# A change to a kernel

A Trainium2 kernel in raw Bass. Each change is traced through the code before it is run; then its result is given, and at the end why.

## The inputs

From the reference program:

~~~python
D_MODEL = 1024
BATCH = 1
SEQ = 512
DEPTH = 1
SSM_EXPAND = 2
SSM_D_INNER = SSM_EXPAND * D_MODEL
SSM_HEAD_DIM = 64
SSM_N_HEADS = SSM_D_INNER // SSM_HEAD_DIM
SSM_N_GROUPS = 4
SSM_D_STATE = 128
SSM_CONV = 4
SSM_CHUNK = 128
SSM_CONV_DIM = SSM_D_INNER + 2 * SSM_N_GROUPS * SSM_D_STATE
ATT_HEAD_DIM = 128
ATT_HEADS_PER_GROUP = 4
ATT_PATTERNS = ((128, 1), (512, 4), (2048, 16))
ATT_N_HEADS = ATT_HEADS_PER_GROUP * len(ATT_PATTERNS)
ATT_QKV_DIM = 3 * ATT_N_HEADS * ATT_HEAD_DIM
ATT_OUT_DIM = ATT_HEADS_PER_GROUP * ATT_HEAD_DIM
ATT_BLOCK = 128
ROPE_THETA = 10000.0
N_BRANCH = 2
D_FF = -(-8 * D_MODEL // (3 * 256)) * 256
IN_PROJ_SIZES = (SSM_D_INNER, SSM_CONV_DIM, SSM_N_HEADS, ATT_QKV_DIM, N_BRANCH * D_MODEL)
IN_PROJ_DIM = sum(IN_PROJ_SIZES)
EPS = 1e-6
DEPTH_2 = 2
N_A_LAYERS = DEPTH_2 // 2
N_B_LAYERS = DEPTH_2 - N_A_LAYERS
A_HEADS = 8
A_HEAD_DIM = D_MODEL // A_HEADS // 2
B_HEADS = 16
B_HEAD_DIM = D_MODEL // B_HEADS
D_FF_2 = 2816
def setup_inputs(seed=0):
    out = dict(first_inputs(seed))
    for name, value in second_inputs(seed + 1).items():
        if name != "x":
            out[name + "_2"] = value
    return out
def setup_inputs(seed=0):
    import zlib
    import numpy as np
    out = dict(_drawn_inputs(seed))
    spreads = {}
    factors = {'b_gate': 8.0,
     'conv_b': 3.439,
     'a_lam_q1_2': 3.432,
     'a_lam_k1_2': 2.911,
     'b_f_2': 21.8,
     'b_norm_pre_2': 4.758}
    for name, (base, spread) in spreads.items():
        noise = np.random.default_rng([zlib.crc32(name.encode()), seed]).standard_normal(out[name].shape)
        drawn = base * np.exp(spread * noise) if base else spread * noise
        out[name] = __import__('jax').numpy.asarray(drawn.astype(out[name].dtype))
    for name, factor in factors.items():
        out[name] = (out[name] * factor).astype(out[name].dtype)
    return out
~~~

## The kernel

This version passes the check below. Parts that the changes do not touch are left out, as marked.

~~~python
import math
from contextlib import ExitStack
import numpy as np
import concourse.bass as bass
from concourse import mybir
F32 = mybir.dt.float32
F32R = mybir.dt.float32r
BF16 = mybir.dt.bfloat16
ACT = mybir.ActivationFunctionType
ALU = mybir.AluOpType
AX = mybir.AxisListType
P = 128
S = 512
NB = S // P
D = 1024
DC = D // P
PANEL = 256
# ... lines 18 to 24 left out
DI, HD, NG, NS, KCONV = 2048, 64, 4, 128, 4
NH = DI // HD
HG = NH // NG
GW = DI // NG
# ... lines 29 to 38 left out
BH = 16
# ... lines 40 to 64 left out
STREAM += [("gates", 8, K1024), ("ao", 4, K512), ("mix", 4, K1024), ("ffn1", 2 * FP, K1024), ("down1", 4, K2816)]
STREAM += [((n, j), 1, K1024) for j in range(PAIRS) for n in ("q2", "k2", "v2")]
STREAM += [("awo", 4, K1024), (("fin", 0), 2 * FP, K1024), (("fout", 0), 4, K2816)]
STREAM += [(k, 1, K1024) for k in (("k3", 0), "f", ("v3", 0), ("q3", 0))]
STREAM += [((n, j), 1, K1024) for j in range(1, PAIRS) for n in ("q3", "k3", "v3")]
STREAM += [("bwo", 4, K1024), (("fin", 1), 2 * FP, K1024), (("fout", 1), 4, K2816)]
PAN, SLB, SPLIT, NPAN = {}, {}, {}, {}
_p = _s = 0
for _k, _n, _c in STREAM:
    PAN[_k], SLB[_k], SPLIT[_k], NPAN[_k] = _p, _s, _c, _n
# ... lines 75 to 77 left out
TWINS = {(a, 0): b for a, b in (("C", ("C", 1)), ("ffn1", ("ffn1", 1)), (("q2", 0), (("k2", 0), 0)), ("awo", ("awo", 1)),
                                (("fin", 0), (("fin", 0), 1)), (("k3", 0), ("f", 0)), ("bwo", ("bwo", 1)), (("fin", 1), (("fin", 1), 1)))}
SECOND = {b: a for a, b in TWINS.items()}
def slab_no(key, panel, k):
    if (key, panel) in TWINS:
        return SLB[key] + 2 * k
    if (key, panel) in SECOND:
# ... lines 85 to 89 left out
for _g in range(NG):
    _u = 4 * _g
    _z, _so, _xs = ("z", _g), ("so", _g - 1), ("xs", _g + 1)
    SCAN += [("mm", _z, 0)] + [("Cp", _u - 2)] * (_g > 0) + [("xt", _u + 2), ("xt", _u + 3), ("G", _g), ("A", _u)]
    SCAN += [("N", _u - 1)] * (_g > 0) + [("epi", _z, 0), ("mm", _z, 1)] + [("Cp", _u - 1)] * (_g > 0) + [("A", _u + 1), ("epi", _z, 1)]
    for _h in range(4):
        if _g:
            SCAN.append(("mm", _so, _h))
        SCAN += ([("Bp", _u)], [("A", _u + 2), ("N", _u)], [("Bp", _u + 1)], [("Cp", _u), ("A", _u + 3), ("N", _u + 1)])[_h]
        if _g:
            SCAN.append(("epi", _so, _h))
    if _g < NG - 1:
        SCAN += [("mm", _xs, 0), ("Cp", _u + 1), ("Bp", _u + 2), ("epi", _xs, 0)]
        SCAN += [("mm", _xs, 1), ("xt", _u + 4), ("xt", _u + 5), ("N", _u + 2), ("Bp", _u + 3), ("epi", _xs, 1)]
# ... lines 104 to 108 left out
USE0 = {t: n for n, t in enumerate([("xt", 0), ("xt", 1)] + [t for t in SCAN if t[0] in ("xt", "Cp")])}
# ... lines 110 to 119 left out
for _u in range(16):
    YSTEPS.append(YSTEPS[-1] + (3 if _u % NB == 0 else 5))
STSTEPS = [0]
for _u in range(16):
    STSTEPS.append(STSTEPS[-1] + (1, 2, 2, 0)[_u % NB])
ATT1 = []
_fill = [("slab", k, 0, h) for k in QKV1(1) for h in range(4)], [("slab", "gates", n, h) for n in range(8) for h in range(4)]
for _j in range(2):
    slots = 0
    for _u in range(8 * _j, 8 * _j + 8):
# ... lines 130 to 144 stand in the diff
    SQUARES0[_k] = DC * len(SQUARES0)
    ADDED0[_k] = SQUARES0[_k] - max(len(ADDED0) - 2, 0)
def w1(qb):
    return (qb + 1) * P, P if qb == 0 else 2 * P
def nblk(qb):
    return 2 * (qb + 1) + (1 if qb == 0 else 2)
TB, TA, TV = [0], [0], [0]
for _u in range(16):
    _n = -(-nblk(_u % 4) // 4)
    TB.append(TB[-1] + _n)
    TA.append(TA[-1] + (_n + 1) // 2)
    TV.append(TV[-1] + _n // 2)
def order2(names):
    project = "awo" if names[0] == "q2" else "bwo"
    out = [("S", 0), ("S", 1), ("M", 0), ("D", 0)]
    late = []
    for j in range(PAIRS):
# ... lines 162 to 166 left out
        for u in range(8 * j, 8 * j + 8):
            if u < 31:
                out.append(("M", u + 1))
            out += [("W", u - 1)] * (u > 0 and names[0] == "q3") + [("T", u)]
            if u < 30:
                out.append(("S", u + 2))
            out += [("W", u - 1)] * (u > 0 and names[0] != "q3")
            if u < 31:
                out.append(("D", u + 1))
            out += late
            late = []
            done = (u - 5) // NB
            if u % NB == 1 and u > NB and names[0] == "q2":
                out.append(("Y", done))
            for part in ("V", "X"):
                if part == "X" and u % NB == 2 and u > NB:
                    out.append(("X", done))
                if fill and (j < PAIRS - 1 or part == "X"):
                    t = fill.pop(0)
                    out += [t] * (t is not None)
                    if t is not None and t[1] != project and t[3] == len(K1024) - 1:
                        late = [("epi", t[1], t[2])]
                if part == "V":
                    out.append(("V", u))
            if u in range(24, 31):
                out.append(("O", u - 24))
    return out + [("W", 31)] + [("Y", 7)] * (names[0] == "q2") + [("X", 7), ("O", 7)]
WEIGHTS = ["w_in", "w_ssm_out", "w_att_out", "w_mix_out", "w_ffn_gate", "w_ffn_up", "w_ffn_down", "a_w_qkv_2", "a_w_o_2", "w_kvf_2",
           "b_w_q_2", "b_w_o_2", "ffn_w_in_2_0", "ffn_w_in_2_1", "ffn_w_out_2_0", "ffn_w_out_2_1"]
def build(nc, I, out):
    ctx = ExitStack()
    with ctx:
# ... lines 199 to 211 left out
        TOP = nc.sbuf_usable_end // 64 * 64
# ... lines 213 to 226 left out
        rstd_bc = r.put("rstd_bc", [P, S])
# ... lines 228 to 239 left out
        XT_AT = TOP - 16 * KB
        XT = Region(XT_AT, TOP).put("XT", [P, DC, S])
# ... lines 242 to 271 left out
        gain = r.put("gain", [P, 2, GW])
# ... lines 273 to 309 left out
        fu = r.put("fu", [P, 4, S + 2])
        facc = r.put("facc", [P, 4, S])
# ... lines 312 to 315 left out
        opB_hi = r.put("opB_hi", [P, DC, S], F32R)
        opB_lo = r.put("opB_lo", [P, DC, S], F32R)
        tbias = Region(A0, A0 + 16 * KB).put("tbias", [P, H2, S])
        q2 = [r.put(f"q2_{j}", [P, 2, S]) for j in range(2)]
        k2 = [r.put(f"k2_{j}", [P, 2, S]) for j in range(2)]
        v2 = [r.put(f"v2_{j}", [P, NB, PANEL]) for j in range(2)]
# ... lines 322 to 332 left out
        fx, fa, fe, fr, fz, fz2, fq = [r.put(n, [P, NB, BH]) for n in ("fx", "fa", "fe", "fr", "fz", "fz2", "fq")]
        fc, f_rows = r.put("fc", [BH, S]), r.put("f_rows", [BH, S])
        PS = ctx.enter_context(nc.psum_tensor("PS", [P, 4, S], F32))
        AUX = ctx.enter_context(nc.psum_tensor("AUX", [P, 4, S], F32))
# ... lines 337 to 343 left out
        evicted = sem("evicted")
# ... lines 345 to 347 left out
        next_sq, next_sum, first_scaled = sem("next_sq"), sem("next_sum"), sem("first_scaled")
# ... lines 349 to 366 left out
        fgate, fprod, hid_high, hid_ready = (sem(n) for n in ("fgate", "fprod", "hid_high", "hid_ready"))
# ... lines 368 to 383 left out
        def wait(eng, s, v):
            if not isinstance(v, int) or v > 0:
                eng.wait_ge(s, v)
        def source(key, panel, i):
# ... lines 388 to 391 left out
            if name in ("C", "B", "xs", "z"):
                first = {"C": DI + DI + NG * NS, "B": DI + DI, "xs": DI + GW * (a or 0), "z": GW * (a or 0)}[name]
# ... lines 394 to 417 left out
        def psum_fm(key, panel, m):
            return PS[:, 2 * ((PAN[key] + panel) % 2) + m, :]
# ... lines 420 to 427 left out
        def _(sp):
            def load_x(n):
                sp.dma_start(XT[:, 2 * n:2 * n + 2, :], xT.rearrange("(c p) t -> p c t", p=P)[:, 2 * n:2 * n + 2, :]).then_inc(x_in[n], 16)
            def fetch_slab(key, panel, k, i):
                w, c0, col, n = source(key, panel, i)
# ... lines 433 to 444 left out
            for key, n, _ in STREAM:
                first = 0
                if (key, 0) in SECOND:
                    continue
                if (key, 0) in TWINS:
# ... lines 450 to 453 left out
                    first = 2 if twin[0] == key else 1
# ... lines 455 to 457 left out
                else:
                    with sp.Fori(first // 2, n // 2) as i:
                        fetch(key, 0, i)
                        fetch(key, 1, i)
            for c in range(DC):
                sp.wait_ge(res_ready, 4 * DC + c + 1)
                sp.dma_start(out[c * P:(c + 1) * P, :], XT[:, c, :]).then_inc(stored, 16)
            sp.wait_ge(stored, 16 * DC)
        @block.gpsimd
        def _(pool):
# ... lines 468 to 477 left out
            with pool.Fori(0, SLABS // RAW - 1) as i:
# ... lines 479 to 483 left out
        def _(pe):
            def operand(key):
                name = key if isinstance(key, str) else key[0]
                return {"so": (yT_hi, yT_lo), "ao": (o1_hi, o1_lo), "mix": (mix_hi, mix_lo), "down1": (hid_hi, hid_lo),
                        "fout": (hid_hi, hid_lo), "q3": (opB_hi, opB_lo)}.get(name, (opA_hi, opA_lo))
            FIRST_USE = {"C": (op_ready, 0), "ffn1": (op_ready, 8), ("q2", 0): (op_ready, 16), "awo": (op_ready, 24),
                         ("fin", 0): (op_ready, 32), ("k3", 0): (op_ready, 40), ("q3", 0): (op_ready, 48), "bwo": (op_ready, 56),
                         ("fin", 1): (op_ready, 64), "mix": (mix_ready, 0), "down1": (hid_ready, 0),
                         ("fout", 0): (hid_ready, FT), ("fout", 1): (hid_ready, 2 * FT)}
            def chunk(key, panel, s, c, k, total):
                hi, lo = operand(key)
                wh, wl = whi[s % SPL], wlo[s % SPL]
                name = key if isinstance(key, str) else key[0]
                if name in TOKEN_MAJOR:
                    for t in range(NB):
                        xh, xl = hi[:, k, t * P:(t + 1) * P], lo[:, k, t * P:(t + 1) * P]
                        for n, (a, b) in enumerate(((xh, wh), (xl, wh), (xh, wl))):
                            last = nc.tensor.matmul(psum_tm(key, panel)[:, t, :], a, b[:, c, :], start=t % 2 == 0 and k + n == 0,
                                                    stop=k == total - 1 and n == 2, skip_group_check=True)
                    return last
                for m in range(1 if name in ("dt", "f") else 2):
                    ah, al = wh[:, c, m * P:(m + 1) * P], wl[:, c, m * P:(m + 1) * P]
                    for n, (a, b) in enumerate(((ah, hi), (ah, lo), (al, hi))):
                        last = nc.tensor.matmul(psum_fm(key, panel, m), a, b[:, k, :], start=k + n == 0, stop=k == total - 1 and n == 2)
                return last
            def twin_mm(key, norm):
                a, b = (key, 0), TWINS[key, 0]
                wait(pe, evicted, 2 * (PAN[a[0]] + 1) - 2)
                wait(pe, evicted, 2 * PAN[key])
                total = sum(SPLIT[key])
                ready, base = FIRST_USE[key]
                order = [(t, c) for c in range(total - 2) for t in (a, b)] + [(a, total - 2), (a, total - 1), (b, total - 2), (b, total - 1)]
                for t, c in order:
                    s = slab_no(*t, c // SLAB)
                    if c % SLAB == 0:
                        pe.wait_ge(slab_split, s + 1)
                    if t == a:
                        pe.wait_ge(ready, base + c + 1)
# ... lines 522 to 528 stand in the diff
                hi, lo = operand(key)
                p = PAN[key] + panel
                nk = len(SPLIT[key])
                s = place(key, panel, k, i)
                if k == 0:
                    wait(pe, evicted, 2 * (p + 2 * i) - 2)
# ... lines 535 to 541 left out
                total = sum(SPLIT[key])
                for c in range(SPLIT[key][k]):
# ... lines 544 to 546 left out
                    last = chunk(key, panel, s, c, c0 + c, total)
# ... lines 548 to 551 left out
            LAST_FOUR = 4
            def last_panel(key):
                panel, nk = 3, len(SPLIT[key])
                hi, lo = operand(key)
                first = nk - LAST_FOUR
                for k in range(first):
                    slab(key, panel, k)
                if first == 0:
                    wait(pe, evicted, 2 * (PAN[key] + panel) - 2)
                for m in range(2):
                    for k in range(first, nk):
# ... lines 563 to 565 left out
                        for c in range(SLAB):
                            ah, al = whi[s % SPL][:, c, m * P:(m + 1) * P], wlo[s % SPL][:, c, m * P:(m + 1) * P]
                            n0 = SLAB * k + c
                            for n, (a, b) in enumerate(((ah, hi), (ah, lo), (al, hi))):
                                last = nc.tensor.matmul(psum_fm(key, panel, m), a, b[:, n0, :], start=n0 + n == 0,
# ... lines 571 to 575 left out
            def sum_squares(k):
                if k == 0:
                    pe.wait_ge(first_in, 16 * N_FIRST)
                if k in NEXT:
                    pe.wait_ge(next_sum, NEXT.index(k) + 1)
                else:
                    pe.wait_ge(acc_ready, ADDED0[k] + (DC - 1 if k in BRANCHES else DC))
                for t in range(NB):
                    last = nc.tensor.matmul(AUX[:, 3, t:t + 1], acc[:, t * P:(t + 1) * P], ones[:, 0:1], start=t == 0, stop=k not in BRANCHES,
                                            skip_group_check=True)
                if k in BRANCHES:
# ... lines 587 to 604 left out
            def factors_between(k, key, panel):
                slab(key, panel, 0)
                sum_squares(k)
                slab(key, panel, 1)
                spread(k)
# ... lines 610 to 623 stand in the diff
                if h == 0:
                    pe.wait_ge(relw_ready, 3)
                    pe.wait_ge(bc_ready, 1)
                if h >= 2:
                    pe.wait_ge(line_ready, 2 * (h - 1))
# ... lines 629 to 632 left out
            for _ in range(WARM_START):
                nc.tensor.matmul(AUX[:, 0, :], rstd_bc[:, 0:P], rstd_bc[:], start=True, stop=True)
# ... lines 635 to 639 left out
            def narrow_transposes(key, rows, width):
                pe.wait_ge(evicted, 2 * (PAN[key] + 1))
# ... lines 642 to 657 left out
            def bank1_free(tok):
                last = LAST1[tok]
                if last is not None and last[0] == "Bp":
                    pe.wait_ge(state_step, STSTEPS[last[1] + 1])
                elif last is not None:
# ... lines 663 to 716 left out
            for tok in ATT1:
# ... lines 718 to 736 left out
                elif kind == "T":
# ... lines 738 to 744 left out
                elif kind == "V":
                    pe.wait_ge(pT1_act, TA[u + 1])
                    wait(pe, pT1_dve, TV[u + 1])
                    if qb == 0 and hh == 0:
                        pe.wait_ge(evicted, 2 * (PAN[("v1", j, AG - 1)] + 1))
                    blocks = [(1, b) for b in range(qb + 1)] + [(2, b) for b in range(qb + 1)] + [(0, b) for b in range(max(qb - 1, 0), qb + 1)]
                    for n, (gi, b) in enumerate(blocks):
# ... lines 752 to 762 left out
            after_norm("ffn1", 1, 2 * FP)
# ... lines 764 to 767 left out
            def attention(names, fox):
                u_base = 32 * fox
                def scores(u):
                    tile, qb = u // NB, u % NB
                    j, hh = tile // 2, tile % 2
                    width, q0 = (qb + 1) * P, qb * P
                    if qb == 0 and hh == 0:
                        pe.wait_ge(evicted, 2 * (max(PAN[(names[0], j)], PAN[(names[1], j)]) + 1))
                    wait(pe, sc_ready, u_base + u)
                    for e in range(2):
                        rows = slice(64 * e, 64 * e + 64)
                        last = nc.tensor.matmul(AUX[:, e, 0:width], q2[j % 2][rows, hh, q0:q0 + P], k2[j % 2][rows, hh, 0:width],
                                                start=True, stop=True)
                    for e in range(2 * fox):
                        last = nc.tensor.matmul(AUX[:, e, q0:width], ident_bf[:], mask1[:, 2 * S + P:2 * S + 2 * P],
                                                start=False, stop=True, skip_group_check=True)
                    last.then_inc(s2_done, 1)
                tiles = 8 * fox
                for tok in order2(names):
# ... lines 787 to 791 left out
                    elif kind == "X":
                        if fox:
# ... lines 794 to 796 left out
                        for n in range(NB):
                            last = nc.tensor.transpose(AUX[:, 2 + fox, n * P:(n + 1) * P], osb2[:, u % 2, n, :], ident[:])
                        last.then_inc(ot2_done, 1)
                        tiles += 1
                    elif kind in "TV":
# ... lines 802 to 804 left out
                        if kind == "T":
                            wait(pe, oT_ready, tiles)
                            if u % (8 * (PAIRS - 1)) < 2:
                                keep_warm(WARM_UNIT, 2 + fox)
                            if fox:
# ... lines 810 to 813 left out
                            for e in range(1 + fox):
                                for b in range(qb + 1):
                                    src = sc[:, u % 2, e, b * P:(b + 1) * P] if fox else dif[:, u % 2, b * P:(b + 1) * P]
                                    last = nc.tensor.transpose(AUX[:, 2 + e, b * P:(b + 1) * P], src, ident[:])
                                last.then_inc(tr2_done, 1)
                        elif kind == "V":
                            pe.wait_ge(pT2_act, U + 1)
                            if qb == 0 and hh == 0:
                                pe.wait_ge(evicted, 2 * (PAN[(names[2], j)] + 1))
                            if fox:
                                pe.wait_ge(pT2_dve, u + 1)
                                for e in range(2):
                                    for b in range(qb + 1):
                                        last = nc.tensor.matmul(AUX[:, 2, e * 64:e * 64 + 64], pT[:, e, b, :],
                                                                v2[j % 2][:, b, hh * P + e * 64:hh * P + e * 64 + 64], start=b == 0, stop=b == qb)
                            else:
                                wait(pe, o2_read, u)
                                for b in range(qb + 1):
                                    last = nc.tensor.matmul(AUX[:, 3, 0:P], pT[:, u % 2, b, :], v2[j % 2][:, b, hh * P:(hh + 1) * P],
                                                            start=b == 0, stop=b == qb)
                            last.then_inc(pv2_done, 1)
            twin_mm(("q2", 0), 3)
            factors_between(3, ("v2", 0), 0)
            slab(("v2", 0), 0, 3)
            attention(("q2", "k2", "v2"), 0)
# ... lines 839 to 877 left out
        def _(act):
            A = nc.scalar.activation
            def col(name, n):
                return vec[:, COL[name] + n:COL[name] + n + 1] if isinstance(n, int) else vec[:, bass.ds(COL[name] + n, 1)]
# ... lines 882 to 896 left out
            def high(dst, src, gain):
                A(dst, src, ACT.Copy, scale=gain).then_inc(op_hi, 1)
            def norm(k):
                act.wait_ge(ss_done, k + 1)
                A(std[:], AUX[:, 3, 0:NB], ACT.Sqrt, bias=EPS, scale=1.0 / D).then_inc(std_ready, 1)
# ... lines 902 to 912 left out
            def conv_panel(key, panel, q0):
                for m in range(2):
                    q = q0 + m
                    act.wait_ge(evicted, 2 * (PAN[key] + panel) + m + 1)
# ... lines 917 to 919 left out
                    A(cacc[:, q % 2, :], cu[:, q % 2, KCONV - 1:KCONV - 1 + S], ACT.Identity, bias=col("conv_b", tile),
                      scale=col("conv_w", 24 * (KCONV - 1) + tile)).then_inc(conv_t0, 1)
# ... lines 922 to 934 left out
            def softplus(p, x, a0, s0, sign):
                act.wait_ge(sp_step, s0 + 1)
                A(p[0][:], x[:], ACT.Abs).then_inc(sp_act, 1)
                act.wait_ge(sp_act, a0 + 1)
                A(p[1][:], p[0][:], ACT.Exp, scale=-1.0).then_inc(sp_act, 1)
                act.wait_ge(sp_act, a0 + 2)
                A(p[0][:], x[:], ACT.Relu, scale=sign).then_inc(sp_act, 1)
# ... lines 942 to 963 left out
            def silu_gate(g, panel):
                act.wait_ge(evicted, 2 * (PAN[("z", g)] + panel) + 2)
# ... lines 966 to 1022 left out
            for tok in ATT1:
                kind, u = tok[0], tok[1]
                if kind == "epi" and tok[1] == "gates":
                    panel = tok[2]
                    for m in range(2):
                        gi, c = panel % 2, 2 * (panel // 2) + m
                        act.wait_ge(evicted, 2 * (PAN["gates"] + panel) + m + 1)
                        A(gate1[:, c, :] if gi else gtmp[:, m, :], gtmp[:, m, :], ACT.Sigmoid, bias=col("b_gate", 8 * gi + c)).then_inc(gate_sig, 1)
# ... lines 1031 to 1042 left out
                elif kind == "T":
# ... lines 1044 to 1054 left out
            for n in range(4):
                load(XT[:, 2 * n:2 * n + 2, :], xT.rearrange("(c p) t -> p c t", p=P)[:, 2 * n:2 * n + 2, :], x_in[n])
# ... lines 1057 to 1059 left out
            for c in range(DC):
                act.wait_ge(evicted, 2 * PAN["mix"] + c + 1)
                high(opA_hi[:, c, :], XT[:, c, :], col("norm_ffn", c))
                squares(XT[:, c, :], 1, c)
            norm(1)
            def ffn1_body(i):
                for m in range(2):
                    act.wait_ge(evicted, 2 * PAN["ffn1"] + 4 * i + m + 1)
                    A(fg[:, m, :], facc[:, m, :], ACT.Silu).then_inc(fgate, 1)
# ... lines 1069 to 1074 stand in the diff
                act.wait_ge(evicted, 2 * PAN["down1"] + c + 1)
                squares(XT[:, c, :], 2, c)
            norm(2)
            def prepare(k, dst, name, first, src_ready):
                for c in range(DC):
                    act.wait_ge(res_ready, src_ready + c + 1)
                    high(dst[:, c, :], XT[:, c, :], col(name, first + c))
                    A(next_squares[:, :, c], XT[:, c, :], ACT.Square).then_inc(next_sq, 1)
            def branch_squares(key, k):
                for c in range(DC - 1):
                    act.wait_ge(evicted, 2 * PAN[key] + c + 1)
                    squares(branch[:, c, :], k, c)
                act.wait_ge(slab_done, slab_end(key, 3))
                squares(PS[:, 2 * ((PAN[key] + 3) % 2) + 1, :], k, DC - 1)
                norm(k)
            def fin(l, k):
                def body(i, first):
                    n0 = 44 * l
                    for half in range(2):
                        for m in range(2):
                            j = 2 * half + m
                            act.wait_ge(evicted, 2 * PAN[("fin", l)] + 4 * i + j + 1)
                            A(facc[:, j, :], fu[:, j, 2:2 + S], ACT.Identity, bias=col("ffn_conv_b_2", 44 * l + FT * half + m + 2 * i),
                              scale=col("ffn_conv_w_2", 132 * l + 88 + FT * half + m + 2 * i)).then_inc(fconv_t0, 1)
                        if half == 0:
                            for m in range(2):
                                act.wait_ge(fconv_tap, 88 * l + 8 * i + 3 + m)
                                A(fg[:, m, :], facc[:, m, :], ACT.Gelu_apprx_tanh).then_inc(fgate, 1)
# ... lines 1103 to 1109 stand in the diff
                for tok in order2(names):
                    kind, u = tok[0], tok[1]
                    if kind in ("slab", "epi"):
                        continue
                    U = 32 * fox + u
                    tile, qb = u // NB, u % NB
                    width = (qb + 1) * P
                    if kind == "M":
                        if fox and qb == 0 and tile < 7:
# ... lines 1119 to 1125 left out
                    elif kind == "T":
                        act.wait_ge(tr2_done, 32 + 2 * u + 1 if fox else u + 1)
                        if fox:
# ... lines 1129 to 1134 left out
                    elif kind == "W" and not fox:
# ... lines 1136 to 1141 left out
                    elif kind == "X":
                        act.wait_ge(ot2_done, 8 * fox + u + 1)
                        A(oT[:, u, :], AUX[:, 2 + fox, :], ACT.Copy, scale=1.0 if fox else subg[:, 0:1]).then_inc(oT_ready, 1)
                    elif kind == "O":
                        act.wait_ge(slab_done, slab_end((names[2], PAIRS - 1), 0))
                        act.wait_ge(oT_ready, 8 * fox + u + 1)
# ... lines 1148 to 1154 left out
            act.wait_ge(evicted, 2 * PAN["down1"] + DC)
            act.wait_ge(hid_ready, FT)
            act.wait_ge(bias_out, 16)
            load(tbias[:], bass.AP(tensor=bias_dram.tensor, offset=P - 1, ap=[[LINE - 1, P], [P * LINE, H2], [1, S]]), tbias_in)
            norm(3)
            softmax_units(("q2", "k2", "v2"), 0)
            branch_squares("awo", 4)
            prepare(5, opA_hi, "ffn_norm_pre_2", 0, DC)
            norm(5)
# ... lines 1164 to 1173 stand in the diff
            load(c_dram, fc[:], c_out)
            A(ccol[:].rearrange("p t h -> p (t h)"), AUX[:, 3, 0:NB * BH], ACT.Copy).then_inc(ccol_ready, 1)
            act.wait_ge(c_out, 16)
            load_negc(0)
            softmax_units(("q3", "k3", "v3"), 1)
            branch_squares("bwo", 8)
            prepare(9, opA_hi, "ffn_norm_pre_2", 8, 3 * DC)
            norm(9)
            fin(1, 9)
            branch_squares(("fout", 1), 10)
        @block.vector
        def _(dve):
            V = nc.vector
            def col(name, n):
                return vec[:, COL[name] + n:COL[name] + n + 1] if isinstance(n, int) else vec[:, bass.ds(COL[name] + n, 1)]
            V.memset(rstd_bc[:], 1.0).then_inc(warm_ready, 1)
            dve.wait_ge(first_in, 16 * N_FIRST)
            n_op = [0]
            def low(dst, src, gain, high_part):
                n_op[0] += 1
                dve.wait_ge(op_hi, n_op[0])
                if gain is None:
                    V.tensor_tensor(dst, src, high_part.bitcast(F32), ALU.subtract).then_inc(op_ready, 1)
                else:
                    V.scalar_tensor_tensor(dst, src, gain, high_part.bitcast(F32), ALU.mult, ALU.subtract).then_inc(op_ready, 1)
# ... lines 1199 to 1206 left out
            def sum_next_squares(k):
                i = NEXT.index(k)
                dve.wait_ge(next_sq, DC * (i + 1))
                V.tensor_reduce(acc[:], next_squares[:], AX.X, ALU.add).then_inc(next_sum, 1)
            def factors_done(k):
# ... lines 1212 to 1228 stand in the diff
            def norm(k):
                factors_done(k)
                V.tensor_copy(rstd_bc[:], AUX[:, 3, :]).then_inc(bc_ready, 1)
                dve.wait_ge(bc_ready, SPREADS.index(k) + 1)
            for c in range(DC):
                dve.wait_ge(x_in[c // 2], 16)
                low(opA_lo[:, c, :], XT[:, c, :], col("norm_mix", c), opA_hi[:, c, :])
# ... lines 1236 to 1240 left out
            norm(0)
# ... lines 1242 to 1244 left out
            def done(key, panel, i=0):
                dve.wait_ge(slab_done, place(key, panel, len(SPLIT[key]) - 1, i) + 1 + 2 * len(SPLIT[key]) * i)
            def conv_panel(key, panel, q0):
                done(key, panel)
                for m in range(2):
                    wait(dve, conv_t0, q0 + m - 1)
                    wait(dve, conv_tap, 3 * q0 + m - 1 if q0 else 0)
                    V.tensor_tensor(cu[:, m, KCONV - 1:KCONV - 1 + S], psum_fm(key, panel, m), rstd_bc[:], ALU.mult).then_inc(evicted, 1)
                for j in range(KCONV - 1):
                    for m in range(2):
# ... lines 1255 to 1260 left out
                        V.scalar_tensor_tensor(cacc[:, m, :], cu[:, m, j:j + S], col("conv_w", 24 * j + tile), cacc[:, m, :],
# ... lines 1262 to 1276 left out
            V.tensor_scalar(subg[:], col("a_subln_2", 0), 1.0 - LAM0, None, ALU.mult).then_inc(lam_step, 1)
            conv_panel("B", 0, 4)
            conv_panel("B", 1, 6)
            def softplus(p, s0, a0):
                a, e, r_, z, z2, q = p
                n = [s0]
                def step(ins):
                    n[0] += 1
                    ins.then_inc(sp_step, 1)
                    dve.wait_ge(sp_step, n[0])
                dve.wait_ge(sp_act, a0 + 2)
                step(V.tensor_scalar(r_[:], e[:], 2.0, None, ALU.add))
                step(V.reciprocal(r_[:], r_[:]))
                step(V.tensor_tensor(z[:], e[:], r_[:], ALU.mult))
                step(V.tensor_tensor(z2[:], z[:], z[:], ALU.mult))
                step(V.tensor_scalar(q[:], z2[:], 1.0 / 15, None, ALU.mult))
                for k in (13, 11, 9, 7, 5, 3):
                    step(V.scalar_tensor_tensor(q[:], q[:], 1.0 / k, z2[:], ALU.add, ALU.mult))
                step(V.scalar_tensor_tensor(q[:], q[:], 1.0, z[:], ALU.add, ALU.mult))
                dve.wait_ge(sp_act, a0 + 3)
                return step, q, a
            def narrow_out(key, rows, x, bias, n, width):
                done(key, 0)
                V.tensor_tensor(rows[:], psum_fm(key, 0, 0)[0:width, :], rstd_bc[0:width, :], ALU.mult).then_inc(evicted, 2)
# ... lines 1301 to 1323 left out
            def scan_step(tok):
# ... lines 1325 to 1349 left out
                elif kind == "Bp":
# ... lines 1351 to 1365 left out
                    def step(ins):
                        k[0] += 1
                        ins.then_inc(y_step, 1)
# ... lines 1369 to 1380 left out
                elif kind == "N":
# ... lines 1382 to 1387 left out
                    V.scalar_tensor_tensor(yn[:, u % 3, :], yb[:], ystat[:, u % 2, 2:3], gain[:, g % 2, :], ALU.mult, ALU.mult).then_inc(yn_ready, 1)
# ... lines 1389 to 1393 left out
            def gate_panel(key, panel):
                done(key, panel)
                g = key[1]
                for t in range(NB):
                    ins = V.tensor_scalar(zbuf[:, t, panel * PANEL:(panel + 1) * PANEL], psum_tm(key, panel)[:, t, :], rstd_col[:, t:t + 1], None, ALU.mult)
                    if t % 2:
                        ins.then_inc(evicted, 1)
            def add_scan_out(key, panel):
                done(key, panel)
                for m in range(2):
                    c = 2 * panel + m
                    if key[1] == 0:
                        V.tensor_copy(y_ssm[:, c, :], psum_fm(key, panel, m)).then_inc(evicted, 1)
                    else:
                        V.tensor_tensor(y_ssm[:, c, :], y_ssm[:, c, :], psum_fm(key, panel, m), ALU.add).then_inc(evicted, 1)
            n_rope = [0]
            def rotate_panel(key):
# ... lines 1411 to 1413 left out
                T = 2 * PAN[key]
# ... lines 1415 to 1420 left out
                for m in range(2):
                    dve.wait_ge(evicted, T + m + 1)
                    V.tensor_tensor(dst[:, 2 * gi + m, :], dst[:, 2 * gi + m, :], rsin[:, m, :], ALU.add).then_inc(rope_done, 1)
                n_rope[0] += 2
            def values_panel(key, dst, first):
                done(key, 0)
                for t in range(NB):
                    ins = V.tensor_scalar(dst[:, t, first:first + PANEL], psum_tm(key, 0)[:, t, :], rstd_col[:, t:t + 1], None, ALU.mult)
                    if t % 2:
                        ins.then_inc(evicted, 1)
# ... lines 1431 to 1435 left out
            def scale_rotations():
                dve.wait_ge(rope_in, 32)
                V.tensor_tensor(cosr[:], cosr[:], rstd_bc[:], ALU.mult).then_inc(rope_scaled, 1)
                V.tensor_tensor(sinr[:], sinr[:], rstd_bc[:], ALU.mult).then_inc(rope_scaled, 1)
# ... lines 1440 to 1456 left out
            for tok in ATT1:
                kind, u = tok[0], tok[1]
                if kind == "epi" and tok[1] == "gates":
# ... lines 1460 to 1462 left out
                    for m in range(2):
                        wait(dve, gate_sig, 2 * panel + m - 1)
                        V.tensor_tensor(gtmp[:, m, :], psum_fm("gates", panel, m), rstd_bc[:], ALU.mult).then_inc(evicted, 1)
# ... lines 1466 to 1483 left out
                elif kind == "T":
# ... lines 1485 to 1503 left out
            for panel in range(4):
                done("ao", panel)
                for m in range(2):
                    c = 2 * panel + m
                    wait(dve, mix_sum, c - 1)
                    V.tensor_tensor(gtmp[:, m, :], psum_fm("ao", panel, m), gate1[:, c, :], ALU.mult).then_inc(evicted, 1)
                for m in range(2):
                    c = 2 * panel + m
                    dve.wait_ge(evicted, 2 * (PAN["ao"] + panel) + m + 1)
# ... lines 1513 to 1518 left out
            def half_done(key):
                dve.wait_ge(first_half_done, 1 + ("mix", "down1", "awo", ("fout", 0), "bwo", ("fout", 1)).index(key))
            def mix_residual(c):
                dve.wait_ge(x_in[c // 2], 32)
                V.tensor_tensor(XT[:, c, :], XT[:, c, :], psum_fm("mix", c // 2, c % 2), ALU.add).then_inc(evicted, 1)
            def mix_operand(c):
                dve.wait_ge(evicted, 2 * PAN["mix"] + c + 1)
                low(opA_lo[:, c, :], XT[:, c, :], col("norm_ffn", c), opA_hi[:, c, :])
                add_squares(1, c)
            for panel in range(3):
                done("mix", panel)
                for m in range(2):
                    mix_residual(2 * panel + m)
                for m in range(2):
                    mix_operand(2 * panel + m)
            half_done("mix")
            mix_residual(6)
            mix_operand(6)
# ... lines 1537 to 1552 stand in the diff
                    V.tensor_tensor(facc[:, 2 + m, :], facc[:, 2 + m, :], fg[:, m, :], ALU.mult).then_inc(fprod, 1)
                for m in range(2):
                    dve.wait_ge(hid_high, 2 * i + m + 1)
                    V.tensor_tensor(hid_lo[:, bass.ds(2 * i + m, 1), :], facc[:, 2 + m:3 + m, :], hid_hi[:, bass.ds(2 * i + m, 1), :].bitcast(F32),
                                    ALU.subtract).then_inc(hid_ready, 1)
            ffn1(0)
            with dve.Fori(1, FP) as i:
                ffn1(i)
            def down_residual(c):
                V.tensor_tensor(XT[:, c, :], XT[:, c, :], psum_fm("down1", c // 2, c % 2), ALU.add).then_inc(evicted, 1)
            for panel in range(3):
                done("down1", panel)
# ... lines 1565 to 1571 left out
            done("down1", 3)
            down_residual(7)
            def next_low(name, first, c, ready0):
                dve.wait_ge(res_ready, ready0 + c + 1)
                low(opA_lo[:, c, :], XT[:, c, :], col(name, first + c), opA_hi[:, c, :])
# ... lines 1577 to 1588 left out
            def final_norm(c):
                V.scalar_tensor_tensor(XT[:, c, :], XT[:, c, :], col("norm_final", c), AUX[:, 3, :], ALU.mult, ALU.mult).then_inc(res_ready, 1)
            chunks(lambda c: None, final_norm, 2, 0, ("a_norm_pre_2", 0))
            def residual(key, k, name, first, nxt, layer):
                def evict(c):
                    V.tensor_copy(branch[:, c, :], psum_fm(key, c // 2, c % 2)).then_inc(evicted, 1)
                for panel in range(3):
                    done(key, panel)
# ... lines 1597 to 1603 left out
                done(key, 3)
# ... lines 1605 to 1608 left out
                def add(c):
                    dve.wait_ge(res_scaled, DC * layer + c + 1)
                    V.scalar_tensor_tensor(XT[:, c, :], AUX[:, 1 + c % 2, :], col(name, first + c), XT[:, c, :], ALU.mult, ALU.add).then_inc(res_ready, 1)
                chunks(scale, add, k, DC * (layer + 1), nxt)
            def fin(l, k):
                T = 2 * PAN[("fin", l)]
                def scale_half(i, half):
                    done(("fin", l), half, i)
                    for m in range(2):
# ... lines 1618 to 1624 stand in the diff
                                j = 2 * half + m
                                if tap == 0:
                                    dve.wait_ge(fconv_t0, 44 * l + 4 * i + j + 1)
                                else:
                                    dve.wait_ge(fconv_tap, 88 * l + 8 * i + 4 * half + 1 + m)
                                V.scalar_tensor_tensor(facc[:, j, :], fu[:, j, tap:tap + S], col("ffn_conv_w_2", 132 * l + 44 * tap + FT * half + m + 2 * i),
                                                       facc[:, j, :], ALU.mult, ALU.add).then_inc(fconv_tap, 1)
                    for m in range(2):
                        dve.wait_ge(fgate, FT * (l + 1) + 2 * i + m + 1)
                        dve.wait_ge(fconv_tap, 88 * l + 8 * i + 7 + m)
                        V.tensor_tensor(facc[:, 2 + m, :], facc[:, 2 + m, :], fg[:, m, :], ALU.mult).then_inc(fprod, 1)
                    for m in range(2):
                        dve.wait_ge(hid_high, FT * (l + 1) + 2 * i + m + 1)
                        V.tensor_tensor(hid_lo[:, bass.ds(2 * i + m, 1), :], facc[:, 2 + m:3 + m, :], hid_hi[:, bass.ds(2 * i + m, 1), :].bitcast(F32),
# ... lines 1639 to 1645 stand in the diff
            def qkv2(key):
                name, j = key
                if name[0] == "v":
                    values_panel(key, v2[j % 2], 0)
                    return
                done(key, 0)
                for m in range(2):
                    if name[0] == "q":
                        V.scalar_tensor_tensor(q2[j % 2][:, m, :], psum_fm(key, 0, m), 0.125, rstd_bc[:], ALU.mult, ALU.mult).then_inc(evicted, 1)
                    else:
                        V.tensor_tensor(k2[j % 2][:, m, :], psum_fm(key, 0, m), rstd_bc[:], ALU.mult).then_inc(evicted, 1)
            def softmax_units(names, fox):
                for tok in order2(names):
# ... lines 1659 to 1661 left out
                    if kind == "epi":
                        qkv2(tok[1])
                        continue
                    U = 32 * fox + u
# ... lines 1666 to 1668 left out
                    if kind == "M":
                        dve.wait_ge(s2_done, U + 1)
                        if fox:
                            wait(dve, tr2_done, 32 + 2 * u - 2 if u > 1 else 0)
                        x = sc[:, u % 2, :, 0:width]
                        if fox:
                            dve.wait_ge(negc_in[tile % 2], 16 * (tile // 2 + 1))
                            dve.wait_ge(ccol_ready, 1)
                            for e in range(2):
                                ins = V.scalar_tensor_tensor(x[:, e], negc[:, tile % 2, e, 0:width], ccol[:, qb, 2 * tile + e:2 * tile + e + 1],
                                                             AUX[:, e, 0:width], ALU.subtract, ALU.add)
                            ins.then_inc(sc_ready, 1)
# ... lines 1681 to 1689 left out
                    elif kind == "T" and fox:
# ... lines 1691 to 1693 left out
                    elif kind == "D":
                        dve.wait_ge(exp2, 2 * U + 2)
                        V.reciprocal(st[:, 6:8], st[:, 4:6]).then_inc(r2_step, 1)
                        if not fox:
# ... lines 1698 to 1706 left out
                    elif kind == "O":
                        low(opA_lo[:, u, :], oT[:, u, :], None, opA_hi[:, u, :])
                    elif kind == "W":
                        wait(dve, ot2_done, 8 * fox + tile - 1)
                        if fox:
# ... lines 1712 to 1720 left out
                        dve.wait_ge(o2_std, u + 1)
                        V.reciprocal(ostat[:, u % 2, 2 * NB:3 * NB], ostat[:, u % 2, NB:2 * NB]).then_inc(o2_rstd, 1)
                        dve.wait_ge(o2_rstd, u + 1)
                        V.tensor_tensor(osb2[:, u % 2], osb2[:, u % 2], ostat[:, u % 2, 2 * NB:3 * NB].unsqueeze(2).broadcast_to([P, NB, P]),
                                        ALU.mult).then_inc(o2_normed, 1)
# ... lines 1726 to 1744 stand in the diff
            residual("bwo", 8, "b_norm_post_2", 0, ("ffn_norm_pre_2", 8), 2)
            fin(1, 9)
            residual(("fout", 1), 10, "ffn_norm_post_2", 8, None, 3)
    return nc
def shape_constants():
# ... lines 1750 to 1772 left out
def kernel(**inputs):
# ... lines 1774 to 1776 left out
    data = {"xT": a["x"][0].T}
    for n in WEIGHTS:
        data[n] = a[n[:-2]][int(n[-1])] if n[:-2] in a else a[n].reshape(a[n].shape[-2:])
    data["vec"] = np.concatenate([a[n].reshape(-1, P) for n, _ in VEC]).T
# ... lines 1781 to 1788 left out
    arrays, I = {}, {}
    for n, v in data.items():
        arrays[f"in_{n}_dram"] = v = np.ascontiguousarray(v)
        I[n] = nc.dram_tensor(f"in_{n}_dram", v.shape, mybir.dt.from_np(v.dtype), kind="ExternalInput").ap()
# ... lines 1793 to 1795 left out
    return np.ascontiguousarray(r.results[0]["out_0_dram"].T).reshape(1, S, D)
~~~

## The check

Each version is built for the chip and then run in the instruction-level simulator with its race detector on. The run must end, and the outputs must be finite and agree with the reference within bounds. A version can fail by a data race, a semaphore race, a deadlock, NaN or inf, wrong values, a read of memory that it has not written, or a refusal by the build. The simulator fills memory that was never written with NaN and refuses most reads of bytes that still belong to an earlier tile.

## Change 1, to the kernel above

~~~diff
--- before.py
+++ after.py
@@ -130,15 +130,16 @@
         ATT1.append(("S", _u))
         if _u:
             ATT1.append(("X", _u - 1))
-        for _part in ("T", "V"):
-            for t in _fill[_j][len(_fill[_j]) * slots // 16:len(_fill[_j]) * (slots + 1) // 16]:
+        for _part in ("T", "V", None):
+            for t in _fill[_j][len(_fill[_j]) * slots // 24:len(_fill[_j]) * (slots + 1) // 24]:
                 ATT1.append(t)
                 if t[3] == len(K1024) - 1:
                     ATT1.append(("epi", t[1], t[2]))
             slots += 1
-            ATT1.append((_part, _u))
+            if _part:
+                ATT1.append((_part, _u))
 ATT1.append(("X", 15))
-NEXT, BRANCHES = (3, 5, 7, 9), (2, 4, 6, 8, 10)
+NEXT, BRANCHES, UNSCALED = (3, 5, 7, 9), (2, 4, 6, 8, 10), (1, 3, 5, 7, 9)
 SPREADS = [k for k in range(11) if k not in BRANCHES]
 SQUARES0, ADDED0 = {}, {}
 for _k in (0, 1) + BRANCHES:
@@ -522,7 +523,7 @@
                     last = chunk(*t, s, c % SLAB, c, total)
                     if c % SLAB == SLAB - 1:
                         last.then_inc(slab_done, 1)
-                    if (t, c) == (a, total - 1) and norm not in NEXT:
+                    if (t, c) == (a, total - 1) and norm == 0:
                         sum_squares(norm)
             def slab(key, panel, k, i=0):
                 name = key if isinstance(key, str) else key[0]
@@ -610,14 +611,14 @@
                 slab(key, panel, 2)
             def after_norm(key, k, panels):
                 twin_mm(key, k)
-                if k in NEXT:
+                if k:
                     factors_between(k, key, 2)
                     slab(key, 2, 3)
                     panel_mm(key, 3)
                 else:
                     spread(k)
                 if panels > 2:
-                    with pe.Fori(2 if k in NEXT else 1, panels // 2) as i:
+                    with pe.Fori(2, panels // 2) as i:
                         panel_mm(key, 0, i)
                         panel_mm(key, 1, i)
             def bias_line(h):
@@ -1069,6 +1070,7 @@
                 for m in range(2):
                     act.wait_ge(fprod, 2 * i + m + 1)
                     A(hid_hi[:, bass.ds(2 * i + m, 1), :], facc[:, 2 + m:3 + m, :], ACT.Copy).then_inc(hid_high, 1)
+            act.wait_ge(first_scaled, 1)
             with act.Fori(0, FP) as i:
                 ffn1_body(i)
             for c in range(DC):
@@ -1103,7 +1105,7 @@
                     for m in range(2):
                         act.wait_ge(fprod, FT * (l + 1) + 2 * i + m + 1)
                         A(hid_hi[:, bass.ds(2 * i + m, 1), :], facc[:, 2 + m:3 + m, :], ACT.Copy).then_inc(hid_high, 1)
-                act.wait_ge(first_scaled, NEXT.index(k) + 1)
+                act.wait_ge(first_scaled, UNSCALED.index(k) + 1)
                 with act.Fori(0, FP) as i:
                     body(i, False)
             def softmax_units(names, fox):
@@ -1164,10 +1166,11 @@
             fin(0, 5)
             branch_squares(("fout", 0), 6)
             prepare(7, opA_hi, "kv_norm_2", 0, 2 * DC)
-            norm(7)
-            softplus((fa, fe), fx, 3, 17, -1.0)
             for c in range(DC):
                 high(opB_hi[:, c, :], XT[:, c, :], col("b_norm_pre_2", c))
+                if c == 3:
+                    norm(7)
+            softplus((fa, fe), fx, 3, 17, -1.0)
             act.wait_ge(c_done, 1)
             A(fc[:], AUX[0:BH, 2, :], ACT.Copy).then_inc(ccol_ready, 1)
             act.wait_ge(ccol_ready, 1)
@@ -1212,17 +1215,20 @@
                 dve.wait_ge(std_ready, k + 1)
                 V.reciprocal(rstd_col[:], std[:]).then_inc(rstd_ready, 1)
                 dve.wait_ge(bc_done, k + 1)
-            def next_norm(k, key, tiles, gain):
-                done(key, 0)
-                for m in range(2):
-                    V.tensor_copy(tiles[m], psum_fm(key, 0, m)).then_inc(evicted, 1)
+            def next_norm(k, panels, tiles, gain, meanwhile=None):
+                for n, (key, panel) in enumerate(panels):
+                    done(key, panel)
+                    for m in range(2):
+                        V.tensor_copy(tiles[2 * n + m], psum_fm(key, panel, m)).then_inc(evicted, 1)
+                if meanwhile:
+                    meanwhile()
                 factors_done(k)
-                dve.wait_ge(evicted, 2 * PAN[key] + 2)
-                for m in range(2):
-                    if gain is None:
-                        ins = V.tensor_tensor(tiles[m], tiles[m], AUX[:, 3, :], ALU.mult)
+                dve.wait_ge(evicted, 2 * (PAN[panels[-1][0]] + panels[-1][1] + 1))
+                for n, tile in enumerate(tiles):
+                    if gain and n < 2:
+                        ins = V.scalar_tensor_tensor(tile, tile, gain, AUX[:, 3, :], ALU.mult, ALU.mult)
                     else:
-                        ins = V.scalar_tensor_tensor(tiles[m], tiles[m], gain, AUX[:, 3, :], ALU.mult, ALU.mult)
+                        ins = V.tensor_tensor(tile, tile, AUX[:, 3, :], ALU.mult)
                 ins.then_inc(first_scaled, 1)
                 V.tensor_copy(rstd_bc[:], AUX[:, 3, :]).then_inc(bc_ready, 1)
                 dve.wait_ge(bc_ready, SPREADS.index(k) + 1)
@@ -1537,16 +1543,15 @@
             done("mix", 3)
             mix_residual(7)
             mix_operand(7)
-            norm(1)
+            next_norm(1, [("ffn1", n) for n in range(2)], [facc[:, m, :] for m in range(4)], None)
             def ffn1(i):
                 T = 2 * PAN["ffn1"]
-                done("ffn1", 0, i)
-                wait(dve, hid_ready, 2 * i)
-                for m in range(2):
-                    V.tensor_tensor(facc[:, m, :], psum_fm("ffn1", 0, m), rstd_bc[:], ALU.mult).then_inc(evicted, 1)
-                done("ffn1", 1, i)
-                for m in range(2):
-                    V.tensor_tensor(facc[:, 2 + m, :], psum_fm("ffn1", 1, m), rstd_bc[:], ALU.mult).then_inc(evicted, 1)
+                if not isinstance(i, int):
+                    dve.wait_ge(hid_ready, 2 * i)
+                    for half in range(2):
+                        done("ffn1", half, i)
+                        for m in range(2):
+                            V.tensor_tensor(facc[:, 2 * half + m, :], psum_fm("ffn1", half, m), rstd_bc[:], ALU.mult).then_inc(evicted, 1)
                 for m in range(2):
                     dve.wait_ge(fgate, 2 * i + m + 1)
                     dve.wait_ge(evicted, T + 4 * i + 3 + m)
@@ -1618,7 +1623,7 @@
                         V.tensor_tensor(fu[:, 2 * half + m, 2:2 + S], psum_fm(("fin", l), half, m), rstd_bc[:], ALU.mult).then_inc(evicted, 1)
                 def pair(i):
                     for half in range(2):
-                        if half or not isinstance(i, int):
+                        if not isinstance(i, int):
                             scale_half(i, half)
                         for tap in range(2):
                             for m in range(2):
@@ -1639,7 +1644,7 @@
                                         ALU.subtract).then_inc(hid_ready, 1)
                 V.memset(fu[:, :, 0:2], 0.0).then_inc(pads, 1)
                 dve.wait_ge(pads, 2 + l)
-                next_norm(k, ("fin", l), [fu[:, m, 2:2 + S] for m in range(2)], None)
+                next_norm(k, [(("fin", l), n) for n in range(2)], [fu[:, m, 2:2 + S] for m in range(4)], None)
                 pair(0)
                 with dve.Fori(1, FP) as i:
                     pair(i)
@@ -1726,19 +1731,20 @@
             dve.wait_ge(lam_act, 2)
             V.scalar_tensor_tensor(lams[:, 4:5], lams[:, 2:3], LAM0, lams[:, 3:4], ALU.add, ALU.subtract).then_inc(lam_step, 1)
             dve.wait_ge(lam_step, 4)
-            next_norm(3, ("q2", 0), [q2[0][:, m, :] for m in range(2)], 0.125)
-            for name in ("k2", "v2"):
-                qkv2((name, 0))
+            next_norm(3, [(("q2", 0), 0), (("k2", 0), 0)], [t[:, m, :] for t in (q2[0], k2[0]) for m in range(2)], 0.125)
+            qkv2(("v2", 0))
             softmax_units(("q2", "k2", "v2"), 0)
             residual("awo", 4, "a_norm_post_2", 0, ("ffn_norm_pre_2", 0), 0)
             fin(0, 5)
             residual(("fout", 0), 6, "ffn_norm_post_2", 0, ("kv_norm_2", 0), 1)
-            next_norm(7, ("k3", 0), [k2[0][:, m, :] for m in range(2)], None)
+            def opB_lows(first):
+                for c in range(first, first + 4):
+                    low(opB_lo[:, c, :], XT[:, c, :], col("b_norm_pre_2", c), opB_hi[:, c, :])
+            next_norm(7, [(("k3", 0), 0)], [k2[0][:, m, :] for m in range(2)], None, lambda: opB_lows(0))
             narrow_out("f", f_rows, fx, bfv[:], 2, BH)
+            opB_lows(4)
             step, q, a = softplus((fa, fe, fr, fz, fz2, fq), 18, 3)
             step(V.scalar_tensor_tensor(fz[:], q[:], 2.0, a[:], ALU.mult, ALU.add))
-            for c in range(DC):
-                low(opB_lo[:, c, :], XT[:, c, :], col("b_norm_pre_2", c), opB_hi[:, c, :])
             qkv2(("v3", 0))
             qkv2(("q3", 0))
             softmax_units(("q3", "k3", "v3"), 1)
~~~

### Trace

1. Hunks in order.
   - ATT1 fill: each `_u` gains a third fill slot (24 divisions, not 16). `UNSCALED` is new.
   - `twin_mm`: `sum_squares` in place only for norm 0.
   - `after_norm`: norm 1 now takes `factors_between`; the loop starts at 2.
   - ACT: new wait `first_scaled >= 1` before the ffn1 loop; `fin` waits `UNSCALED.index(k) + 1`.
   - ACT: `norm(7)` moves to after the fourth `opB_hi`; softplus comes after all eight.
   - DVE `next_norm`: takes a list of panels, evicts all raw, optional `meanwhile`, then scales in place.
   - DVE: ffn1 trip 0 and `fin` trip 0 use it with two panels.
   - DVE: `("q2",0)` and `("k2",0)` are both evicted raw and scaled later; `opB_lo` is split 4 + 4.

2. ATT1. With j=0 there are 3 fills × 4 = 12 slab tokens if `QKV1(1)` has 3 keys, and 32 for the gates; other lengths divide likewise. At slots = 0 the range is 0 to len//24; at slots = 23 it ends at len. Every token is emitted once, in order, with its `epi` after h = 3. The last slot of j=0 is the `None` part of `_u = 7`, still before `("S", 8)`. PE, ACT and DVE walk the same list. What the `epi` bodies overwrite is partly left out, so nothing is claimed there.

3. PSUM banks for ffn1. `psum_fm` takes banks 2*(p%2)+m. Twin panels 0 and 1 fill all four. `factors_between(1, "ffn1", 2)` begins slab 0 of panel 2, whose wait is `evicted >= 2*(PAN+2) - 2`, meaning panel 0 evicted. DVE does `done(key, 0)`, evicts panel 0, then panel 1, before `factors_done(1)`. So PE can go on to `sum_squares(1)` and `spread(1)`, which `factors_done` needs. There is no cycle. `panel_mm(key, 3)` completes panel 3; the loop then runs i = 2..10 with FP = 11. Panels 0..21 are all covered.

4. Does `sum_squares(1)` wait rightly? k=1 is not in `NEXT`, so it takes `acc_ready, ADDED0[1] + DC`, as printed. The adds of chunk 0..7 are DVE work ahead of `next_norm(1)`. That resolves.

5. `first_scaled` counts. Increments come in order of norms 1, 3, 5, 7, 9. `fin(0, 5)` waits index 2 + 1 = 3; `fin(1, 9)` waits 5; ffn1 waits 1. Each is the value after its own scaling. The increment sits on the last of the four scalings, and DVE is a strict FIFO queue.

6. ffn1 trip 0. ACT's Silu reads `facc[:, m]` after `first_scaled >= 1`. DVE multiplies `facc[:, 2 + m]` after `fgate`, which follows `first_scaled`, so the scaled bytes are visible. Trips 1 to 10 evict through `rstd_bc`, after the `bc_ready` wait at the end of `next_norm`. In `fin`, pair(0) reads `fu` on ACT behind `first_scaled`, and the DVE taps wait `fconv_t0`. Both close.

7. Scaling operands: `scalar_tensor_tensor(tile, tile, gain, AUX[:, 3, :])` and `tensor_tensor(tile, tile, AUX[:, 3, :])` each have one PSUM input, which the Trainium skill's PSUM page allows for VectorE. The in-place read of the raw tile is guarded by `dve.wait_ge(evicted, 2 * (PAN[last] + panel + 1))`.

8. Norm 3: `next_norm(3, [(("q2", 0), 0), (("k2", 0), 0)], ..., 0.125)`. Let E = 2*PAN[("q2",0)]; PAN of k2 is one higher, that of v2 two higher. Raw copies of q2[0] take `evicted` to E+2, raw copies of k2[0] to E+4. Only after that come `factors_done(3)` and four in-place scalings, which increment only `first_scaled` at the end. Then `rstd_bc` is copied, and `qkv2(("v2", 0))` takes `evicted` to E+6.

9. Which wait holds the PE reader of those tiles? `scores(0)` does `pe.wait_ge(evicted, 2 * (max(PAN[(names[0], j)], PAN[(names[1], j)]) + 1))`, which is E+4, and `wait(pe, sc_ready, 0)`, skipped because 0 is not positive. E+4 is now met by the raw k2 copies. Before the change, k2 was evicted by `qkv2` after the q2 scalings, so E+4 then implied finished q2 and k2; now it implies neither.

10. Could another order cover it? PE runs `twin_mm(("q2", 0), 3)`, then `factors_between(3, ("v2", 0), 0)`: slab 0 (waits E+2), `sum_squares(3)` (waits `next_sum`), slab 1, `spread(3)`, slab 2; then slab 3, then `attention`. `spread(3)` makes the AUX factors that the scalings consume, so it precedes them. Slabs 2 and 3 of v2 take the weight semaphores; their `evicted` wait occurs only at k == 0. A wait on `first_scaled`, `bc_ready` or v2's eviction does not appear among the printed lines from this `twin_mm` to the first scores. Lines 535-541 and 787-791 are left out; `scores` itself and the tail after `factors_between` are printed whole.

11. `order2` starts with `("S", 0), ("S", 1)`; unit 1 has qb = 1 and no `evicted` wait at all. So the matmul on `q2[0][rows, 0, 0:128]` and `k2[0][rows, 0, 0:128]` is unordered against DVE's in-place multiplication of the same bytes. PE and DVE are independent streams, and the Trainium skill's architecture page says they synchronize only through semaphores. In time, about 48 v2 matmuls lie between `spread` and the scores against four 512-column DVE operations, so values may well come out right, but nothing orders them. The finding is a read-write conflict in SBUF.

12. Norm 7. Scores there wait max(PAN q3, PAN k3); q3 is evicted last, after `next_norm(7)` on DVE, so k2[0] is scaled by then. `opB_lows(0)` needs `op_hi` of chunks 0 to 3, which ACT issues before `norm(7)`. `narrow_out` comes before `opB_lows(4)` and precedes ACT's softplus wait on `sp_step` 18. ACT's highs 4 to 7 depend on nothing from DVE after its raw `k3` copies. No cycle. PE's `op_ready, 48` base still counts opB lows in order. Older users of the opB bytes are left out.

13. Weighing: semaphores and PSUM turnover hold in ffn1, `fin` and norm 7. The first fault met is the one at norm 3, where `evicted` reaches the score wait before the tiles are scaled. It is an absent order on every schedule, so a race detector should report it; wrong values would follow only if the timing is unlucky. The forecast is a data race on q2[0] / k2[0].

Verdict before the run: it fails with a data race (chance of passing: 9 in 100).

### Result

The version failed with a data race.

~~~text
RaceCondition: Single-core race (core 0)
READ(k2_0_158) without proper synchronization with prior op WRITE(k2_0_158) which is DVE instruction #911, but this READ is only synchronized with DVE instructions through #908.
Prior Instruction I-16668 : DVE TensorTensor out=[dt.float32@k2_0_158_set:[[1024, 128], [1, 512]]] in=[dt.float32@k2_0_158_set:[[1024, 128], [1, 512]], dt.float32@AUX_set+1536:[[2048, 128], [1, 512]]] op=AluOpType.mult 
Current Instruction I-7746 :  PE Matmult wait:S[evicted]>=198 out=[dt.float32@AUX_set:[[2048, 128], [1, 128]]] in=[dt.float32@k2_0_158_set:[[1024, 64], [1, 128]], dt.float32@q2_0_156_set:[[1024, 64], [1, 128]]] start_tensor_calc=True stop_tensor_calc=True tile_size=(64, 128) tile_position=(0, 0) 
~~~

## Trying a fix

Steps 9 to 11 found this: the reader is `scores(0)`, whose `S[evicted]>=198` is step 9's E+4, reached at DVE #908 by the raw k2 copies; write #911 is the last scaling. The first score needs the second `first_scaled` increment, norm 3's.

~~~diff
--- before.py
+++ after.py
@@ -837,4 +837,5 @@
             factors_between(3, ("v2", 0), 0)
             slab(("v2", 0), 0, 3)
+            pe.wait_ge(first_scaled, 2)
             attention(("q2", "k2", "v2"), 0)
             for n in range(2):
~~~

Norms 1 and 3 raise `first_scaled` to 2 on the last in-place scaling, so every score follows all four. The scalings need only `spread(3)` and earlier PE work, so no cycle forms. Norm 5's increment is ordered after both counted ones. Fox scores already wait for q3, evicted after norm 7's scaling. The remaining risk is a hidden fault in norm 5 or 7, above all left-out older users of the opB bytes now written earlier. Chance of passing: 85 in 100.

The patched version passed the check.

The run confirms that waiting for norm 3's increment closes the race; the patched version was not run on a chip. It cures the fault and keeps the whole change. It asks slightly more than the first score needs: `scores(0)` reads only the `m = 0` halves of `q2[0]` and `k2[0]`, and the increment sits on the scaling of the `m = 1` half of `k2[0]`. "Write #911 is the last scaling" is false: without an offset, `out` is the first half of `k2[0]`, the third of four. Nor are the raw copies #908: `V.reciprocal` and two `q2[0]` scalings lie between them and #911. No other place needs mending.

## Why change 1 failed

The rule is from a skill page: engines run in parallel and synchronize only through semaphores, so a count protects only what precedes its increment. Before the change `qkv2(("k2", 0))` raised that count after the `q2[0]` scalings on the same queue, so one wait covered both tiles. A chip lacks the order too; likely the intervening `v2` matmuls often hide it, but no run on a chip is shown.

The trace in hindsight. The trace's forecast was right, and steps 8 to 11 decided it.

Step 2 is false in "if `QKV1(1)` has 3 keys" giving "3 fills × 4 = 12 slab tokens": three keys at four slabs each make 12, and the fills per unit have no part in it. Its conclusion, that all tokens are emitted, stands.

Step 10 rested partly on left-out lines; the result settles that none of them orders the pair. Step 3 took FP as 11, which fits `D_FF_2 = 2816` over `PANEL`, though its defining line is not printed. The patched version keeps every hunk, so the closings of steps 3 to 7 and 12 met no objection in the simulator.

To carry over. When a change turns an evict-and-scale into a raw evict followed by in-place scaling, check every consumer of those tiles that waits on the eviction count, and see whether some wait orders it after the scaling of the bytes it reads. That may be the scaling's own increment or, as for the fox scores here, a count raised later on the same queue.
